# A change to a kernel

A Trainium2 kernel in raw Bass. Each change is traced through the code before it is run; then its result is given, and at the end why.

## The inputs

From the reference program:

~~~python
D_MODEL = 1024
BATCH = 1
SEQ = 512
DEPTH = 2
N_MIXERS = 2
N_A = (DEPTH + 1) // 2
N_B = DEPTH // 2
SSM_EXPAND = 2
D_INNER = SSM_EXPAND * D_MODEL
SSM_HEAD_DIM = 64
SSM_HEADS = D_INNER // SSM_HEAD_DIM
SSM_GROUPS = 8
SSM_HPG = SSM_HEADS // SSM_GROUPS
SSM_STATE = 128
CONV_K = 4
CONV_DIM = D_INNER + 2 * SSM_GROUPS * SSM_STATE
SSM_IN_DIM = D_INNER + CONV_DIM + SSM_HEADS
NORM_GROUP = D_INNER // SSM_GROUPS
CHUNK = 128
DT_MIN = 0.001
DT_MAX = 0.1
MLA_HEADS = 16
Q_LORA = 384
KV_LORA = 256
QK_NOPE = 64
QK_ROPE = 32
V_DIM = 64
QK_DIM = QK_NOPE + QK_ROPE
MLA_IN_DIM = Q_LORA + KV_LORA + QK_ROPE
ROPE_THETA = 10000.0
Q_BLOCK = 128
D_FF = 2816
EPS = 1e-6
DEPTH_2 = 1
HEAD_DIM = 64
BLOCK = 128
SWA_Q_HEADS = 8
SWA_KV_HEADS = 2
SWA_GROUP = SWA_Q_HEADS // SWA_KV_HEADS
WINDOW = 128
SWA_WIDTH = SWA_Q_HEADS * HEAD_DIM
KV_WIDTH = SWA_KV_HEADS * HEAD_DIM
LRU_WIDTH = D_MODEL // 4
LRU_BLOCKS = 8
LRU_BLOCK_W = LRU_WIDTH // LRU_BLOCKS
CONV_WIDTH = 4
LRU_C = 8.0
def setup_inputs(seed=0):
    out = dict(first_inputs(seed))
    for name, value in second_inputs(seed + 1).items():
        if name != "x":
            out[name + "_2"] = value
    return out
def setup_inputs(seed=0):
    import zlib
    import numpy as np
    out = dict(_drawn_inputs(seed))
    spreads = {}
    factors = {'mla_q_a_norm': 5.921,
     'mla_kv_a_norm': 3.462,
     'mla_q_norm': 5.507,
     'mla_k_norm': 5.454,
     'lru_ba_2': 64.0,
     'lru_bx_2': 50.66,
     'b_router_group_2': 18.292,
     'b_router_expert_2': 53.933,
     'norm_ffn_2': 2.84,
     'sinks_2': 3.836,
     'conv_b_2': 5.262}
    for name, (base, spread) in spreads.items():
        noise = np.random.default_rng([zlib.crc32(name.encode()), seed]).standard_normal(out[name].shape)
        drawn = base * np.exp(spread * noise) if base else spread * noise
        out[name] = jnp.asarray(drawn.astype(out[name].dtype))
    for name, factor in factors.items():
        out[name] = (out[name] * factor).astype(out[name].dtype)
    return out
~~~

## The kernel

This version passes the check below. Parts that the changes do not touch are left out, as marked.

~~~python
import concourse.bass as bass
import concourse.mybir as mybir
from concourse.alu_op_type import AluOpType as ALU
F32 = mybir.dt.float32
F32R = mybir.dt.float32r
I32 = mybir.dt.int32
ACT = mybir.ActivationFunctionType
AX = mybir.AxisListType.X
P = 128
T = 512
NT = T // P
D = 1024
KD = D // P
# ... lines 14 to 20 left out
CONV_TILES = CONV_DIM // P
# ... lines 22 to 30 left out
N_GROUPS, PER_GROUP, N_EXPERTS, D_EXPERT = 4, 4, 16, 256
NL = N_GROUPS + N_EXPERTS
LRU_C = 8.0
EXTRA = 7
BLOCKS = N_EXPERTS + EXTRA
# ... lines 36 to 43 left out
def span(n):
    return slice(n * P, (n + 1) * P)
def flat(t):
    return t.rearrange("p a b -> p (a b)")
SHARED = {}
for shared, names in (("lru scalar", ("w hi by scalar", "lru u", "lru gate a", "lru gate x", "lru a", "lru a2", "lru tanh", "root", "gelu")),
                      ("lru vector", ("lru margin", "lru conv", "log a", "gated x", "one less a2", "lru", "lam", "decay rate", "csp", "slopes")),
# ... lines 51 to 59 stand in the diff
                      ("head scalar", ("sq q", "sq k", "v stored", "rr log", "rr")),
                      ("head vector", ("sums", "normal")),
                      ("expert load 0", ("acs load 0",)),
                      ("expert load 1", ("acs load 1",)),
                      ("expert load 2", ("acs stored",)),
                      ("expert load 3", ("load first rows",)),
                      ("column", ("mod", "cols", "rounded", "end set", "decay set"))):
# ... lines 67 to 72 left out
        self.te, self.ve, self.ae, self.ge, self.se = nc.tensor, nc.vector, nc.scalar, nc.gpsimd, nc.sync
        self.base = (nc.sbuf_base + 63) // 64 * 64
# ... lines 75 to 82 left out
    def up(self, name, key, by=1):
        sem = self.sem(name)
        name, full = SHARED.get(name, name), name
        self.counts[name] += by
        self.seen[full, key] = self.counts[name]
        return sem, by
    def at(self, name, key):
        sem = self.sem(name)
        if self.values:
            return sem, self.values[name, key]
        return sem, 1
    def last(self, name):
        return self.sem(name), self.counts[SHARED.get(name, name)]
    def sb(self, name, shape, dt=F32):
        size = 4
        for n in shape[1:]:
            size *= n
        if size >= 1024:
            self.base = (self.base + 63) // 64 * 64
        self.n_names += 1
        t = self.nc.alloc_sbuf_tensor_at(f"{name}_{self.n_names}", list(shape), dt, offset=self.base)
        self.base += (size + 31) // 32 * 32
        assert self.base <= self.nc.sbuf_usable_end, (name, self.base)
        return t
    def sb_both(self, name, shape):
        at = self.base
        rounded = self.sb(name, shape, F32R)
        self.base = at
# ... lines 111 to 127 left out
        for half in range(2):
# ... lines 129 to 163 left out
    for stage, units in (("ffn00", ffn(0, 0)), ("ssm", ssm), ("ffn01", ffn(0, 1)), ("ffn10", ffn(1, 0)), ("mla", mla),
                         ("ffn11", ffn(1, 1)), ("mixer", mixer), ("moe", moe)):
# ... lines 166 to 176 left out
    ge = k.ge
# ... lines 178 to 181 left out
    ae = k.ae
    ae.wait_ge(*k.at(f"load {u % SLOTS}", u))
    ae.activation(k.w_hi[:, u % SLOTS, :], k.raw[:, u % SLOTS, :], ACT.Copy).then_inc(*k.up("w hi by scalar", u))
def split_vector(k, u):
    if u < len(k.units):
        k.ve.wait_ge(*k.at("w hi by scalar" if u in k.by_scalar else "w hi", u))
        k.ve.tensor_tensor(k.w_lo[:, u % SLOTS, :], k.raw[:, u % SLOTS, :], k.w_hi[:, u % SLOTS, :].bitcast(F32), ALU.subtract).then_inc(*k.up("split", u))
def block(k, u, b, bank, x, first, stop):
    te = k.te
    x_hi, x_lo = x
    hi, lo = k.w_hi[:, u % SLOTS, span(b)], k.w_lo[:, u % SLOTS, span(b)]
# ... lines 193 to 195 left out
def matmul_unit(k, u, banks, rhs, start=True, stop=True):
    te = k.te
    _, kt, mt = k.units[u]
    te.wait_ge(*k.at("split", u))
    for m, b in enumerate(banks):
        for n in range(kt):
            ins = block(k, u, n * mt + m, b, rhs(n), start and n == 0, stop and n == kt - 1)
# ... lines 203 to 214 stand in the diff
        if between:
            between(n)
SHIFTED = ("mixer", "moe")
def gain(k, stage, m):
    return k.col("norm_w", NORM_AT[stage] * KD + m)
def norm_tensor(k, stage):
    te = k.te
    te.wait_ge(*k.at("summed", (stage, KD - 1)))
# ... lines 223 to 225 left out
def inverse_rms_scalar(k, stage, n, bank):
    ae = k.ae
    ae.wait_ge(*k.at("ones read", stage))
    ae.activation(k.nr[:, :], k.bank[bank][:, :], ACT.Ln, bias=k.eps[:, 0:1], scale=1.0 / n).then_inc(*k.up("log", stage))
    ae.wait_ge(*k.last("log"))
    ae.activation(k.nr[:, :], k.nr[:, :], ACT.Exp, scale=-0.5).then_inc(*k.up("inverse rms", stage))
# ... lines 232 to 234 left out
    ve = k.ve
# ... lines 236 to 246 left out
def norm_scalar(k, stage, shift, between=None):
    ae = k.ae
# ... lines 249 to 258 left out
def residual_vector(k, tag, m, bank, gate, following=None, rows=None):
    ve = k.ve
# ... lines 261 to 269 left out
    ve = k.ve
# ... lines 271 to 276 left out
    ve.tensor_tensor(k.nacc[:, :], k.nacc[:, :], k.nsq[:, m % 2, :], ALU.add).then_inc(*k.up("summed", (following, m)))
def residual_scalar(k, tag, m, following):
    ae = k.ae
# ... lines 280 to 287 left out
    rows = [("norm_w", d["norm_w"].rearrange("a b (k p) -> (a b k) p", p=P), 48),
            ("ssm_conv_b", d["ssm_conv_b"].rearrange("a (k p) -> (a k) p", p=P), 32),
            ("ssm_norm_w", d["ssm_norm_w"].rearrange("a (k p) -> (a k) p", p=P), 16),
            ("q_a", d["mla_q_a_norm"].rearrange("a (k p) -> (a k) p", p=P), 3),
            ("kv_a", d["mla_kv_a_norm"].rearrange("a (k p) -> (a k) p", p=P), 2),
            ("norm_mix", d["norm_mix_2"].rearrange("a (k p) -> (a k) p", p=P), 8),
# ... lines 294 to 304 left out
    k.col_at, placed = {}, []
# ... lines 306 to 314 left out
    sb = k.sb
    k.bank = [k.nc.alloc_psum_tensor(f"bank{b}", [P, T], F32) for b in range(8)]
    k.x = sb("x", [P, KD, T])
    k.h_at = k.base
    k.h_hi = sb("h_hi", [P, KD, T], F32R)
    k.h_lo = sb("h_lo", [P, KD, T], F32R)
    k.h_end = k.base
    k.ring_at = k.base
# ... lines 323 to 331 left out
    k.ident = sb("ident", [P, P])
# ... lines 333 to 337 left out
    k.cols = sb("cols", [P, 3, P])
    k.eps = sb("eps", [P, 1])
# ... lines 340 to 351 left out
    k.base = k.stage_at
def setup_pool(k):
    ge = k.ge
# ... lines 355 to 362 left out
    ge.affine_select(out=k.ident[:, :], in_=k.ident[:, :], compare_op=ALU.not_equal, fill=1.0, base=0, pattern=[[-1, P]],
                     channel_multiplier=1).then_inc(*k.up("const", "ident"))
    ge.affine_select(out=k.causal01[:, :], in_=k.causal01[:, :], compare_op=ALU.is_ge, fill=0.0, base=0, pattern=[[1, P]],
                     channel_multiplier=-1).then_inc(*k.up("const", "causal01"))
    for n, sign in ((1, -1), (3, 1)):
        ge.affine_select(out=masks[:, span(n)], in_=masks[:, span(n)], compare_op=ALU.is_ge, fill=NEG, base=0, pattern=[[-sign, P]],
                         channel_multiplier=sign).then_inc(*k.up("const", "masks"))
    split_pool(k, 0, 2)
def setup_sync(k):
    for tt in range(NT):
        k.se.dma_start(k.xn[:, tt, :], k.d["x"][0, span(tt), :]).then_inc(*k.up("load x", tt, 16))
def setup_scalar(k, placed):
    ae = k.ae
    ae.wait_ge(*k.at("const", "table"))
    for t, r, n, ap in placed:
        first = (t, r) == (0, 0)
        ae.dma_start(k.table[r:r + n, t, :], ap).then_inc(*k.up("load first rows" if first else "load table", "all", 16))
# ... lines 380 to 388 stand in the diff
    ae.wait_ge(*k.at("cols", "eps"))
def column_scalar(k):
    ae = k.ae
    ae.wait_ge(*k.at("cols", "rest"))
    ae.activation(k.c_act[:, :], k.col("c", 0, KD), ACT.Silu).then_inc(*k.up("c act", "c"))
def small_loads(k):
    ae = k.ae
# ... lines 396 to 399 left out
def setup_tensor(k):
    te = k.te
    te.wait_ge(*k.at("load first rows", "all"))
    te.wait_ge(*k.at("const", "ident"))
    te.transpose(k.bank[7][:, 0:FIRST_ROWS], k.table[0:FIRST_ROWS, 0, :], k.ident[0:FIRST_ROWS, 0:FIRST_ROWS]).then_inc(*k.up("turned", "first rows"))
# ... lines 405 to 408 left out
    te = k.te
    if m >= 4:
        te.wait_ge(*k.at("x", ("setup", m - 4)))
    for tt in range(NT):
        ins = te.transpose(k.bank[3 + m % 4][:, span(tt)], k.xn[:, tt, span(m)], k.ident[:, :])
    ins.then_inc(*k.up("turned", ("x", m)))
def column_tensor(k):
    te = k.te
# ... lines 417 to 419 left out
        ins = te.transpose(k.bank[6][:, span(t)], k.table[:, t, :], k.ident[:, :])
    ins.then_inc(*k.up("turned", "table"))
def setup_vector(k):
    ve = k.ve
    masks = k.masks
    ve.memset(k.eps[:, :], EPS).then_inc(*k.up("cols", "eps"))
    ve.memset(k.nacc[:, :], 0.0).then_inc(*k.up("summed", "setup"))
    ve.wait_ge(*k.at("const", "masks"))
    ve.tensor_copy(k.ident_r[:, :], k.ident[:, :]).then_inc(*k.up("rounded", "ident"))
    ve.tensor_copy(k.ones_r[:, :], k.ones[:, :]).then_inc(*k.up("rounded", "ones"))
    ve.tensor_copy(k.causal_r[:, :], masks[:, 0:5 * P]).then_inc(*k.up("rounded", "masks"))
# ... lines 431 to 457 stand in the diff
    ve.tensor_copy(k.cols[:, 0, FIRST_ROWS:P], k.bank[6][:, FIRST_ROWS:P]).then_inc(*k.up("cols", "rest"))
    ve.tensor_copy(flat(k.cols[:, 1:3, :]), k.bank[6][:, P:3 * P]).then_inc(*k.up("cols", "rest"))
NEXT = {"setup": "ffn00", "ffn00": "ssm", "ssm": "ffn01", "ffn01": "ffn10", "ffn10": "mla", "mla": "ffn11", "ffn11": "mixer",
        "mixer": "moe"}
def ffn_tiles(k, with_mod):
    k.base = k.mod_end_at if with_mod else k.stage_at
# ... lines 464 to 479 left out
    u0 = k.unit_at[stage]
    split_pool(k, u0 + 2, u0 + 2 * HALF_UNITS + 2)
def ffn_tensor(k, stage):
    te = k.te
    for half in range(2):
        u0, down = ffn_units(k, stage, half)
# ... lines 486 to 525 left out
def ffn_scalar(k, stage, mod_tiles=None):
    ae = k.ae
    for half in range(2):
        u0, down = ffn_units(k, stage, half)
# ... lines 530 to 551 left out
def gate_hi_scalar(k, stage, half, j, down):
    ae = k.ae
# ... lines 554 to 556 left out
    ae.activation(k.g_hi[:, j, :], k.prod[:, :], ACT.Copy).then_inc(*k.up("g hi", (stage, half, j)))
def ffn_vector(k, stage, mod_tiles=None):
    ve = k.ve
    for half in range(2):
        u0, down = ffn_units(k, stage, half)
        for j in range(HALF_FF):
# ... lines 563 to 570 left out
            elif half == 0:
                ve.wait_ge(*k.at("inverse rms", stage))
            ve.wait_ge(*k.at("unit", u0 + 2 * j))
# ... lines 574 to 580 stand in the diff
        gate_lo_vector(k, stage, half, HALF_FF - 1)
        if mod_tiles:
# ... lines 583 to 592 left out
    ve = k.ve
# ... lines 594 to 599 left out
    ve = k.ve
# ... lines 601 to 605 left out
    k.base = k.stage_at
# ... lines 607 to 613 left out
    ae = k.ae
    if (tiles, j) != ((0, 1), 0):
        before = (tiles, j - 1) if j else ((tiles[0] - 2, tiles[1] - 2), HALF_FF)
# ... lines 617 to 622 left out
    ve = k.ve
# ... lines 624 to 630 left out
    te = k.te
    te.wait_ge(*k.at("mod added", ((6, 7), HALF_FF)))
    for n in range(first, last):
        ins = te.matmul(k.bank[7 if n < MOD_EARLY else 0][:, n:n + 1], k.mod_acc[:, span(n)], k.ones[:, 0:1], start=True, stop=True)
    ins.then_inc(*k.up("mod summed", last))
def mod_take_vector(k, first, last):
    ve = k.ve
# ... lines 638 to 640 left out
    ve = k.ve
# ... lines 642 to 649 left out
    te = k.te
# ... lines 651 to 654 left out
def projection_vector(k, tag, u0, gate, bank=lambda m: DOWN_BANKS[m % 2]):
# ... lines 656 to 664 left out
    ae = k.ae
# ... lines 666 to 668 left out
    ae.activation(e, e, ACT.Exp, scale=-1.0).then_inc(*k.up("softplus a", (key, 1)))
# ... lines 670 to 672 left out
    ve = k.ve
# ... lines 674 to 685 left out
    sb = k.sb
    k.base = k.stage_at
# ... lines 688 to 707 left out
    rows = lambda t: flat(t)[0:SSM_HEADS, :]
# ... lines 709 to 734 left out
        before = (g, c - 2) if c >= 2 else (g - 1, c + 2)
# ... lines 736 to 741 left out
    ge = k.ge
# ... lines 743 to 745 left out
    ge.affine_select(out=k.pick[:, :], in_=k.pick[:, :], compare_op=ALU.not_equal, fill=1.0, base=-(P - 1), pattern=[[0, P]],
                     channel_multiplier=1).then_inc(*k.up("pick", 1))
# ... lines 748 to 774 left out
    ge = k.ge
# ... lines 776 to 781 left out
    te = k.te
    u0 = k.unit_at["ssm"]
# ... lines 784 to 792 left out
        ins = te.transpose(k.bank[5][:, P + c * SSM_HEADS:P + (c + 1) * SSM_HEADS], k.acs_t[:, span(c)], k.ident[0:SSM_HEADS, 0:SSM_HEADS])
# ... lines 794 to 842 left out
    te = k.te
# ... lines 844 to 854 left out
        ins = block(k, u, n, SSM_OUT_BANKS[m], (k.y_hi[:, t, :], k.y_lo[:, t, :]), t == 0, t == 2 * KD - 1)
# ... lines 856 to 858 left out
    te = k.te
    grp = k.grp[:, g % 2]
    if g or c:
        before = (g, c - 1) if c else (g - 1, NT - 1)
# ... lines 863 to 873 left out
    te = k.te
# ... lines 875 to 885 left out
        ins = te.matmul(o, k.xdt[:, h, :], k.lt[:, h, :], start=c == 0, stop=True)
# ... lines 887 to 892 left out
    ae, d = k.ae, k.d
    u0 = k.unit_at["ssm"]
# ... lines 895 to 962 left out
    u0 = ssm_unit(k, GROUPS, 0)
# ... lines 964 to 966 left out
    ae = k.ae
# ... lines 968 to 970 left out
    ae = k.ae
# ... lines 972 to 976 left out
def ssm_take_scalar(k, g, n):
    ae = k.ae
# ... lines 979 to 981 left out
    else:
# ... lines 983 to 985 left out
        ae.activation(k.conv[:, n % 2, :], k.u[:, n % 2, CONV_K - 1:], ACT.Identity, bias=k.col("ssm_conv_b", tile),
                      scale=k.col("ssm_conv_w", CONV_TILES * 3 + tile)).then_inc(*k.up("conv tap", (g, n)))
def ssm_silu_scalar(k, g, n):
    ae = k.ae
# ... lines 990 to 997 left out
    ve = k.ve
    u0 = k.unit_at["ssm"]
# ... lines 1000 to 1006 left out
        rows = slice(e * HEAD_P, (e + 1) * HEAD_P)
# ... lines 1008 to 1043 left out
    u0 = ssm_unit(k, GROUPS, 0)
# ... lines 1045 to 1080 left out
    ve = k.ve
# ... lines 1082 to 1094 left out
    ve = k.ve
# ... lines 1096 to 1101 left out
        ins = ve.scalar_tensor_tensor(k.conv[:, b, :], k.u[:, b, i:i + T], k.col("ssm_conv_w", CONV_TILES * i + tile), k.conv[:, b, :], ALU.mult, ALU.add)
        ins.then_inc(*(k.up("conv", (g, n)) if i == CONV_K - 2 else k.up("conv step", (g, n, i))))
def ssm_seg_vector(k, g, c):
    ve = k.ve
# ... lines 1106 to 1113 left out
    ve = k.ve
# ... lines 1115 to 1133 left out
    ve = k.ve
# ... lines 1135 to 1144 left out
    ve = k.ve
# ... lines 1146 to 1154 left out
    ve = k.ve
# ... lines 1156 to 1159 left out
class RowAttention:
# ... lines 1161 to 1197 left out
    def scores_tensor(self, key, banks, q, kk, extra, before=None):
        k, te = self.k, self.k.te
# ... lines 1200 to 1209 left out
    def scores_vector(self, key, turn, banks, scale, sink=None):
        k, ve = self.k, self.k.ve
# ... lines 1212 to 1222 left out
    def weights_scalar(self, key, turn, banks, scale, sink=None, before=None, before_banks=3):
        k, ae = self.k, self.k.ae
# ... lines 1225 to 1227 left out
        for b, tiles in enumerate(self.score_banks()):
            for i, j, n, at in tiles:
                ae.activation(self.prob[:, turn, self.prob_at(i):self.prob_at(i) + n * P], k.bank[banks[b]][:, at:at + n * P], ACT.Exp, scale=scale,
                              bias=self.less[:, turn, i:i + 1], accum_out=self.total[:, turn, i:i + 1]).then_inc(*k.up("weights", (key, b)))
# ... lines 1232 to 1234 left out
        k, ve = self.k, self.k.ve
# ... lines 1236 to 1244 left out
        k, ge = self.k, self.k.ge
# ... lines 1246 to 1250 left out
        k, ve = self.k, self.k.ve
# ... lines 1252 to 1255 left out
    def turn_tensor(self, key, turn, b, bank, normal="normal weights"):
        k, te = self.k, self.k.te
        te.wait_ge(*k.at(normal, key))
        for j, i0, n, at in self.turn_banks()[b]:
# ... lines 1260 to 1267 left out
        k, ae = self.k, self.k.ae
# ... lines 1269 to 1271 left out
        k, ve = self.k, self.k.ve
# ... lines 1273 to 1276 left out
        k, te = self.k, self.k.te
# ... lines 1278 to 1527 left out
def mla_vector(k):
# ... lines 1529 to 1562 left out
    for h in range(MLA_HEADS + 1):
# ... lines 1564 to 1580 left out
        if h and h % 2 == 0:
            pair = h // 2 - 1
# ... lines 1583 to 1638 left out
def mla_normalise_vector(k, h):
    ve = k.ve
    by = lambda n, width: k.rr[:, n * NT:(n + 1) * NT].unsqueeze(2).broadcast_to([P, NT, width])
# ... lines 1642 to 1859 left out
def mixer_values_tensor(k, s):
# ... lines 1861 to 1864 left out
    pair = s // 2
# ... lines 1866 to 1951 left out
def mixer_step_scalar(k, s):
# ... lines 1953 to 1963 left out
    if s >= 2 and s % 2:
        pair = (s - 2) // 2
# ... lines 1966 to 2167 left out
def y_scale_vector(k, name):
    ve = k.ve
    k0, n = Y_PARTS[name]
    ve.wait_ge(*k.at("inverse rms", name))
# ... lines 2172 to 2177 left out
def y_lo_vector(k, m):
    k.ve.wait_ge(*k.at("y hi", m))
    k.ve.tensor_tensor(k.y_lo[:, m, :], k.nht[:, m % 2, :], k.y_hi[:, m, :].bitcast(F32), ALU.subtract).then_inc(*k.up("y lo", m))
EXTRAS_AT = [3 * n + 2 for n in range(EXTRA)]
PLACE_OF = [N_EXPERTS + EXTRAS_AT.index(b) if b in EXTRAS_AT else b - sum(e < b for e in EXTRAS_AT) for b in range(BLOCKS)]
UNITS_USED = [(0, i) for i in range(4)]
for _b in range(1, BLOCKS):
    UNITS_USED += [(_b, i) for i in range(4)] + [(_b - 1, 4), (_b - 1, 5)]
UNITS_USED += [(BLOCKS - 1, 4), (BLOCKS - 1, 5)]
# ... lines 2187 to 2192 stand in the diff
    k.e_lo, k.e_raw = k.sb_both("e_lo", [P, RING, UNIT])
    k.e_hi = sb("e_hi", [P, RING, UNIT], F32R)
    k.gate_row = sb("gate_row", [P, D])
    k.final_row = sb("final_row", [P, D])
# ... lines 2197 to 2219 left out
    k.over = sb("over", [P, BLOCKS + 1])
    k.list_i = sb("list_i", [P, BLOCKS + 1], I32)
    k.choice_i = sb("choice_i", [P, BLOCKS + 1], I32)
# ... lines 2223 to 2229 stand in the diff
    k.base = k.h_at
# ... lines 2231 to 2251 stand in the diff
    k.ht_lo = sb("ht_lo", [P, 2, 2 * P], F32R)
    k.ht_exact = sb("ht_exact", [P, 2, 2 * P])
# ... lines 2254 to 2257 left out
def moe_load(k, b, i, expert):
    se, d, n = k.se, k.d, TURN[b, i]
    if n >= RING:
        used, part = UNITS_USED[n - RING]
        se.wait_ge(*(k.at("gate up", (used, part // 2)) if part < 4 else k.at("expert down", (used, part))))
    raw = k.e_raw[:, n % RING, :]
    if i < 4:
        rows = d[("w_gate_2", "w_up_2")[i % 2]][0, expert, :, :].rearrange("o (p k) m -> p (o k) m", k=KD)[:, i // 2 * 4:i // 2 * 4 + 4, :]
        se.dma_start(raw.rearrange("p (k m) -> p k m", k=4), rows).then_inc(*k.up(f"expert load {n % RING}", (b, i), 16))
    else:
        se.dma_start(raw, d["w_down_2"][0, expert, (i - 4) * P:(i - 3) * P, :].rearrange("o p m -> p (o m)")).then_inc(*k.up(f"expert load {n % RING}", (b, i), 16))
def moe_sync(k):
# ... lines 2270 to 2272 left out
    expert = {b: slice(PLACE_OF[b], PLACE_OF[b] + 1) for b in range(BLOCKS) if b not in EXTRAS_AT}
# ... lines 2274 to 2294 left out
def moe_split_scalar(k, b, i):
    ae, n = k.ae, TURN[b, i]
    ae.wait_ge(*k.at(f"expert load {n % RING}", (b, i)))
    ae.activation(k.e_hi[:, n % RING, :], k.e_raw[:, n % RING, :], ACT.Copy).then_inc(*k.up("expert hi by scalar", (b, i)))
def moe_split_vector(k, b, i):
    if b in EXTRAS_AT:
        return
    ve, n = k.ve, TURN[b, i]
    ve.wait_ge(*k.at("expert hi by scalar" if n < 4 else "expert hi", (b, i)))
    ve.tensor_tensor(k.e_lo[:, n % RING, :], k.e_raw[:, n % RING, :], k.e_hi[:, n % RING, :].bitcast(F32), ALU.subtract).then_inc(*k.up("expert lo", (b, i)))
def moe_pool(k):
# ... lines 2306 to 2313 left out
    for m in range(KD):
        ge.tensor_scalar(k.gate_diag[:, m, :], k.ident[:, :], k.mod[:, 40 + m:41 + m], None, ALU.mult).then_inc(*k.up("diagonal", m))
    ge.wait_ge(*k.at("h turned", (NT - 1, 1)))
    ge.memset(k.rows[:, :, :], 0.0).then_inc(*k.up("rows set", 0))
    ge.wait_ge(*k.at("placed", "rows"))
# ... lines 2319 to 2322 left out
    ge.wait_ge(*k.at("expert lo", (0, 3)))
    for n in range(4, RING):
        moe_split_pool(k, *UNITS_USED[n])
    for n in range(RING, len(UNITS_USED)):
# ... lines 2327 to 2329 left out
        moe_split_pool(k, b, i)
        if i == 5:
# ... lines 2332 to 2341 stand in the diff
        k.ge.indirect_dma_start(k.rows_out[:, :], bass.IndirectOffsetOnAxis(k.choice_i[:, PLACE_OF[b]:PLACE_OF[b] + 1], 0), k.yo[:, b % 2, :], None,
                                bounds_check=2 * T - 1, oob_is_err=False).then_inc(*k.up(f"rows stored {b % 2}", b, 16))
def moe_rows_pool(k, b):
    if b < BLOCKS:
# ... lines 2346 to 2384 left out
def moe_down_tensor(k, b):
# ... lines 2386 to 2392 stand in the diff
            n = TURN[b, 4 + m] % RING
            if half == 0:
                te.wait_ge(*unit_ready(k, b, 4 + m))
            if b in EXTRAS_AT:
                ins = te.matmul(out, k.ht_exact[:, b % 2, span(m)], k.e_raw[:, n, cols], start=m == 0, stop=m == 1)
# ... lines 2398 to 2402 left out
            if half or m:
                ins.then_inc(*k.up("expert down", (b, 4 + m) if half else (b, "half")))
def moe_tensor(k):
    te, u0 = k.te, k.unit_at["moe"]
    norm_tensor(k, "moe")
    te.wait_ge(*k.at("split", u0))
# ... lines 2409 to 2414 left out
    moe_turn_h_tensor(k, 0, 0)
    te.wait_ge(*k.at("logits", "moe"))
    for tt in range(NT):
        ins = te.transpose(k.bank[0][:, tt * NL:(tt + 1) * NL], k.logits_t[:, span(tt)], k.ident[0:NL, 0:NL])
    ins.then_inc(*k.up("turned", "logits"))
# ... lines 2420 to 2425 stand in the diff
    te.matmul(bank[:, 0:NT * N_EXPERTS], k.causal01_r[:, :], flat(k.both[:, :, :]), start=True, stop=False)
    for tt in range(NT - 1):
        te.matmul(bank[:, (tt + 1) * N_EXPERTS:NT * N_EXPERTS].rearrange("p (a b) -> p a b", b=N_EXPERTS), k.ones_r[:, :],
                  k.both[:, tt, :].unsqueeze(1).broadcast_to([P, NT - 1 - tt, N_EXPERTS]), start=False, stop=tt == NT - 2)
# ... lines 2430 to 2440 stand in the diff
        ins = te.matmul(k.bank[HIDDEN_BANK][:, 0:BLOCKS + 1], k.row_one[:, n, :], k.block_token[:, n, :], start=n == 0, stop=n == 2 * NT - 1)
# ... lines 2442 to 2458 stand in the diff
        moe_gate_up_tensor(k, b)
        if b + 1 < BLOCKS:
# ... lines 2461 to 2466 stand in the diff
        for m in range(2):
# ... lines 2468 to 2473 stand in the diff
        te.wait_ge(*k.at("route", "logits"))
    if (i, half) == (NT - 1, 1):
        te.wait_ge(*k.at("h natural", (0, 0)))
    for m in range(4 * half, 4 * half + 4):
        out = k.bank[NATURAL_BANKS[half][i]][:, span(m % 4)]
# ... lines 2479 to 2489 stand in the diff
        ae.wait_ge(*k.at("rows turned", (b, j)))
        rows = k.xt_exact if b in EXTRAS_AT else k.xt_hi
        ae.activation(rows[:, 4 * j:4 * j + 4, :], k.bank[TURNED_BANKS[j]][:, :].rearrange("p (a b) -> p a b", a=4), ACT.Copy).then_inc(*k.up("rows hi", (b, j)))
def moe_out_scalar(k, b):
# ... lines 2494 to 2496 left out
    for half in range(2):
        ae.wait_ge(*k.at("expert down", (b, 5) if half else (b, "half")))
        if b == 0 and half == 0:
            ae.wait_ge(*k.at("placed", "weights"))
        ae.activation(k.yo[:, b % 2, half * T:(half + 1) * T], k.bank[OUT_BANKS[half]][:, :], ACT.Copy, scale=k.slot_weight[:, PLACE_OF[b]:PLACE_OF[b] + 1]).then_inc(*k.up("expert out", (b, half)))
def moe_scalar(k):
# ... lines 2503 to 2506 left out
    ae.dma_start(k.final_row[:, :], d["norm_final_2"].partition_broadcast(P)).then_inc(*k.up("load final", "all", 16))
# ... lines 2508 to 2511 left out
    for i in range(NT):
        tt = natural_tile(k, i)
        moe_natural_scalar(k, i, 1)
        ae.wait_ge(*k.at("h natural", (i, 1)))
        ae.dma_start(k.rows_in[span(tt), :], k.h_rows[:, tt, :]).then_inc(*k.up("h stored", "all", 16))
        if i == 0:
            moe_split_scalar(k, 0, 1)
    for name in ("group", "expert"):
# ... lines 2520 to 2534 stand in the diff
        if b:
            ae.wait_ge(*k.at("expert prod", b - 1))
        ae.activation(k.eact[:, :], k.bank[UP_GATE_BANKS[b % 2]][:, 0:D_EXPERT], ACT.Silu).then_inc(*k.up("expert act", b))
        if b + 1 < BLOCKS:
# ... lines 2539 to 2541 left out
        ae.wait_ge(*k.at("hidden turned", b))
        hidden = k.ht_exact if b in EXTRAS_AT else k.ht_hi
        ae.activation(hidden[:, b % 2, :], k.bank[HIDDEN_BANK][:, 0:2 * P], ACT.Copy).then_inc(*k.up("hidden hi", b))
    moe_out_scalar(k, BLOCKS - 1)
# ... lines 2546 to 2554 stand in the diff
    tt = natural_tile(k, i)
# ... lines 2556 to 2558 left out
    dealt = k.h_rows[:, tt, :].rearrange("p (k m a) -> p m k a", k=KD, m=KD)[:, half * 4:half * 4 + 4]
# ... lines 2560 to 2570 stand in the diff
    ve = k.ve
    shape = [P, NT, 4]
# ... lines 2573 to 2632 left out
def overflow_vector(k):
    ve = k.ve
    ends = k.more[:, 1, :]
    wide_more = [P, EXTRA, N_EXPERTS]
    ve.tensor_tensor(k.extra_of[:, :, :], ends.unsqueeze(1).broadcast_to(wide_more), k.extra[:, :].unsqueeze(2).broadcast_to(wide_more), ALU.is_le).then_inc(*k.up("overflow", "passed"))
    ve.wait_ge(*k.last("overflow"))
    ve.tensor_reduce(k.more[:, 3, 0:EXTRA], k.extra_of[:, :, :], AX, ALU.add).then_inc(*k.up("overflow", "sum"))
    ve.wait_ge(*k.last("overflow"))
    ve.tensor_scalar(k.more[:, 3, 0:EXTRA], k.more[:, 3, 0:EXTRA], float(N_EXPERTS - 1), None, ALU.min).then_inc(*k.up("overflow", "least"))
    ve.wait_ge(*k.last("overflow"))
    ve.tensor_copy(k.extra_i[:, :], k.more[:, 3, 0:EXTRA]).then_inc(*k.up("overflow", "experts"))
def lists_vector(k):
    ve = k.ve
    row_shape, block_shape = [P, NT * 2, P], [P, NT * 2, BLOCKS + 1]
    ve.wait_ge(*k.at("const", "token"))
    ve.wait_ge(*k.last("slots"))
    ve.tensor_scalar(k.in_block_i[:, :], k.slot_i[:, :], P - 1, None, ALU.bitwise_and).then_inc(*k.up("placed", "in block i"))
    ve.tensor_scalar(k.block_i[:, :], k.slot_i[:, :], 7, None, ALU.logical_shift_right).then_inc(*k.up("placed", "block i"))
    ve.wait_ge(*k.last("placed"))
# ... lines 2652 to 2658 stand in the diff
    ve.tensor_tensor(k.block_token[:, :, :], k.block_one[:, :, :], flat(k.token[:, :, :]).unsqueeze(2).broadcast_to(block_shape),
                     ALU.mult).then_inc(*k.up("placed", "block token"))
    for half in range(2):
# ... lines 2662 to 2667 stand in the diff
    ve.wait_ge(*k.last("placed"))
    ve.scalar_tensor_tensor(k.list_i[:, :], place, 2.0 * T, k.over[:, :], ALU.add, ALU.add).then_inc(*k.up("placed", "rows"))
    ve.tensor_scalar(k.choice_i[:, :], place, 2.0 * T, None, ALU.add).then_inc(*k.up("placed", "choices"))
def slot_weights_vector(k):
# ... lines 2672 to 2675 left out
    ve.tensor_copy(hi, k.weight[:, :, :]).then_inc(*k.up("placed", "weight hi"))
    ve.wait_ge(*k.last("placed"))
    ve.tensor_tensor(lo, k.weight[:, :, :], hi.bitcast(F32), ALU.subtract).then_inc(*k.up("placed", "weight lo"))
    ve.wait_ge(*k.last("placed"))
    for part in range(2):
        ve.tensor_tensor(by_tile(k.block_weight[:, :, part, :]), by_tile(k.block_one[:, :, :]),
                         k.weight_parts[:, part, :, :].bitcast(F32).rearrange("p c t -> p t c").unsqueeze(3).broadcast_to([P, NT, 2, BLOCKS + 1]),
                         ALU.mult).then_inc(*k.up("placed", "block weight"))
def take_weights_vector(k):
    ve = k.ve
    hi, lo = (k.bank[SPARE_BANK][:, part * (BLOCKS + 1):(part + 1) * (BLOCKS + 1)] for part in range(2))
    ve.wait_ge(*k.at("listed", "weights"))
    ve.tensor_copy(k.slot_weight[:, :], hi).then_inc(*k.up("placed", "weights hi"))
    ve.wait_ge(*k.last("placed"))
    ve.tensor_tensor(k.slot_weight[:, :], k.slot_weight[:, :], lo, ALU.add).then_inc(*k.up("placed", "weights"))
# ... lines 2691 to 2714 left out
def moe_rows_lo_vector(k, b):
    ve = k.ve
    if b in EXTRAS_AT:
        return
    for j in range(2):
        ve.wait_ge(*k.at("rows hi", (b, j)))
        ve.tensor_tensor(k.xt_lo[:, 4 * j:4 * j + 4, :], k.bank[TURNED_BANKS[j]][:, :].rearrange("p (a b) -> p a b", a=4),
                         k.xt_hi[:, 4 * j:4 * j + 4, :].bitcast(F32), ALU.subtract).then_inc(*k.up("rows lo", (b, j)))
def moe_vector(k):
# ... lines 2724 to 2735 left out
    choice_less_vector(k)
# ... lines 2737 to 2749 stand in the diff
                moe_split_vector(k, b + 1, i)
        ve.wait_ge(*k.at("expert act", b))
# ... lines 2752 to 2757 stand in the diff
        if b not in EXTRAS_AT:
            ve.wait_ge(*k.at("hidden hi", b))
# ... lines 2760 to 2780 stand in the diff
    plan(k)
    setup_tiles(k)
    placed = tables(k)
    setup_sync(k)
    setup_pool(k)
    setup_scalar(k, placed)
# ... lines 2787 to 2852 left out
~~~

## The check

Each version is built for the chip and then run in the instruction-level simulator with its race detector on. The run must end, and the outputs must be finite and agree with the reference within bounds. A version can fail by a data race, a semaphore race, a deadlock, NaN or inf, wrong values, a read of memory that it has not written, or a refusal by the build. The simulator fills memory that was never written with NaN and refuses most reads of bytes that still belong to an earlier tile. The race detector takes semaphore waits and drains, with what follows from them, as order. Queue order serves between TensorE's matmuls and transposes, except in the row-tile case below; on another engine it does not order a compute instruction's write after an earlier compute instruction's read, whatever the distance. It also counts as data races, when nothing orders them, two engines on one PSUM bank and 32-partition quadrant, reads included; two matmuls from different row tiles of one tiling mode into one bank and quadrant; and two Pool instructions in which different Q7 cores both read or both write the same 16 partitions, the cores being counted from each operand's start partition. A wait on an engine's compute instruction covers its earlier compute instructions. Most reads of SBUF or PSUM bytes last written under another tensor's name are refused, padding included.

## Change 1, to the kernel above

~~~diff
--- before.py
+++ after.py
@@ -51,9 +51,9 @@
                       ("logs", ("softplus a", "log")),
                       ("set", ("const", "gates set", "window set", "pick", "rotate")),
                       ("lists", ("angle", "logits")),
-                      ("expert tensor", ("h turned", "ranked", "listed", "x turned", "gate row", "rows turned", "gate up", "hidden turned", "expert down")),
-                      ("expert scalar", ("expert hi by scalar", "h natural", "x natural", "expert act", "rows hi", "hidden hi", "expert out", "gate natural", "combined a", "y square",
-                                         "y log", "y rms")),
+                      ("expert tensor", ("h turned", "ranked", "listed", "y summed", "gate row", "rows turned", "gate up", "hidden turned", "expert down")),
+                      ("expert scalar", ("expert hi by scalar", "h natural", "expert act", "rows hi", "hidden hi", "expert out", "gate natural", "combined a", "y square",
+                                         "y eps", "y log", "y rms")),
                       ("expert vector", ("route", "slots", "overflow", "choice", "placed", "gate diag", "expert lo", "expert prod", "rows lo", "hidden lo", "combined",
                                          "y sum", "y final")),
                       ("row scores", ("top", "less", "sum")),
@@ -203,12 +203,12 @@
     ins.then_inc(*k.up("unit", u))
 def first_units(k, stage, us, banks, between=None):
     te = k.te
-    for u in us:
-        te.wait_ge(*k.at("split", u))
     for n in range(KD):
         te.wait_ge(*k.at("h hi", (stage, n)))
         te.wait_ge(*k.at("h lo", (stage, n)))
         for u, b in zip(us, banks):
+            if n == 0:
+                te.wait_ge(*k.at("split", u))
             ins = block(k, u, n, b, k.h(n), n == 0, n == KD - 1)
             if n == KD - 1:
                 ins.then_inc(*k.up("unit", u))
@@ -380,9 +380,10 @@
     exp_tables(k)
     ae.wait_ge(*k.at("cols", "first"))
     for m in range(KD):
+        ae.wait_ge(*k.at("turned", ("x", m)))
+        ae.activation(k.h_hi[:, m, :], k.bank[3 + m % 4][:, :], ACT.Copy, scale=gain(k, "ffn00", m)).then_inc(*k.up("h hi", ("ffn00", m)))
+    for m in range(KD):
         ae.wait_ge(*k.at("x", ("setup", m)))
-        ae.activation(k.h_hi[:, m, :], k.x[:, m, :], ACT.Copy, scale=gain(k, "ffn00", m)).then_inc(*k.up("h hi", ("ffn00", m)))
-    for m in range(KD):
         if m >= 2:
             ae.wait_ge(*k.at("summed", ("ffn00", m - 2)))
         ae.activation(k.nsq[:, m % 2, :], k.x[:, m, :], ACT.Square).then_inc(*k.up("square", ("ffn00", m)))
@@ -431,27 +432,24 @@
     ve.wait_ge(*k.at("turned", "first rows"))
     ve.tensor_copy(k.cols[:, 0, 0:FIRST_ROWS], k.bank[7][:, 0:FIRST_ROWS]).then_inc(*k.up("cols", "first"))
     ve.wait_ge(*k.last("cols"))
-    for m in range(KD + 1):
-        if m == 0:
-            setup_take_vector(k, 0)
-        if m + 1 < KD:
-            setup_take_vector(k, m + 1)
+    for m in range(KD):
+        ve.wait_ge(*k.at("h hi", ("ffn00", m)))
+        ve.scalar_tensor_tensor(k.h_lo[:, m, :], k.bank[3 + m % 4][:, :], gain(k, "ffn00", m), k.h_hi[:, m, :].bitcast(F32), ALU.mult,
+                                ALU.subtract).then_inc(*k.up("h lo", ("ffn00", m)))
         if m < 2:
             split_vector(k, m)
-        if m < KD:
-            ve.wait_ge(*k.at("h hi", ("ffn00", m)))
-            ve.scalar_tensor_tensor(k.h_lo[:, m, :], k.x[:, m, :], gain(k, "ffn00", m), k.h_hi[:, m, :].bitcast(F32), ALU.mult,
-                                    ALU.subtract).then_inc(*k.up("h lo", ("ffn00", m)))
+        if m:
+            setup_take_vector(k, m - 1)
+    setup_take_vector(k, KD - 1)
     split_vector(k, 2)
+    split_vector(k, 3)
     for m in range(KD):
         ve.wait_ge(*k.at("square", ("ffn00", m)))
         ve.wait_ge(*k.last("summed"))
         ve.tensor_tensor(k.nacc[:, :], k.nacc[:, :], k.nsq[:, m % 2, :], ALU.add).then_inc(*k.up("summed", ("ffn00", m)))
 def setup_take_vector(k, m):
     ve = k.ve
-    ve.wait_ge(*k.at("turned", ("x", m)))
     ve.tensor_copy(k.x[:, m, :], k.bank[3 + m % 4][:, :]).then_inc(*k.up("x", ("setup", m)))
-    ve.wait_ge(*k.last("x"))
 def column_vector(k):
     ve = k.ve
     ve.wait_ge(*k.at("turned", "table"))
@@ -574,7 +572,8 @@
             if half or j:
                 ve.wait_ge(*k.last("prod"))
             ve.tensor_tensor(k.act[:, :], k.bank[GATE_BANKS[j % 2]][:, :], k.nr[:, :], ALU.mult).then_inc(*k.up("scaled gate", (stage, half, j)))
-            split_vector(k, u0 + 2 * j + 3)
+            if (stage, half, j) != ("ffn00", 0, 0):
+                split_vector(k, u0 + 2 * j + 3)
             if mod_tiles:
                 mod_add(k, mod_tiles[half], j, half)
         gate_prod_vector(k, stage, half, HALF_FF - 1, u0)
@@ -2187,6 +2186,7 @@
 TURN = {unit: n for n, unit in enumerate(UNITS_USED)}
 TURNED_BANKS, UP_GATE_BANKS, HIDDEN_BANK, OUT_BANKS, SPARE_BANK = (0, 1), (2, 3), 4, (5, 6), 7
 NATURAL_BANKS = (3, 4, 5, 6), (1, 2, 0, 3)
+LAST_BANKS = ((0, 1), (2, 3), (HIDDEN_BANK, SPARE_BANK), OUT_BANKS)
 def moe_tiles(k):
     sb = k.sb
     k.base = k.stage_at
@@ -2223,7 +2223,7 @@
     k.slot_weight = sb("slot_weight", [P, BLOCKS + 1])
     k.weight = sb("weight", [P, 2, NT])
     k.weight_parts = sb("weight_parts", [P, 2, 2, NT], F32R)
-    k.y_ss = sb("y_ss", [P, NT])
+    k.y_ss = sb("y_ss", [P, 2, NT])
     k.y_rr = sb("y_rr", [P, NT])
     k.base = k.stage_at
     k.picked = sb("picked", [P, NT * 2, D])
@@ -2231,21 +2231,18 @@
     k.rows = sb("rows", [P, 3, D])
     k.xt_hi = sb("xt_hi", [P, KD, P], F32R)
     k.xt_lo = sb("xt_lo", [P, KD, P], F32R)
-    yo_at = k.base
     k.yo = sb("yo", [P, 2, D])
     k.xt_exact = sb("xt_exact", [P, KD, P])
     assert k.base <= k.h_end
-    k.base = yo_at
+    k.base = k.ring_at
+    k.h_rows = sb("h_rows", [P, NT, D])
     k.row_one = sb("row_one", [P, NT * 2, P], F32R)
     k.block_one = sb("block_one", [P, NT * 2, BLOCKS + 1])
     k.block_token = sb("block_token", [P, NT * 2, BLOCKS + 1], F32R)
     k.block_weight = sb("block_weight", [P, NT * 2, 2, BLOCKS + 1], F32R)
-    k.base = k.ring_at
-    k.h_rows = sb("h_rows", [P, NT, D])
-    k.x_rows = sb("x_rows", [P, NT, D])
-    k.base -= 2 * D * 4
+    k.base = k.ring_at + (NT + 2) * D * 4
     k.causal01_r = sb("causal01_r", [P, P], F32R)
-    k.base += (D - P) * 4
+    k.base = k.ring_at + (NT + 3) * D * 4
     k.gate_diag = sb("gate_diag", [P, KD, P])
     k.base = k.norm_at
     k.ht_hi = sb("ht_hi", [P, 2, 2 * P], F32R)
@@ -2332,10 +2329,6 @@
             moe_store_pool(k, b - 2)
     for b in (BLOCKS - 2, BLOCKS - 1):
         moe_store_pool(k, b)
-    for tt in range(NT):
-        a, b = k.picked[:, 2 * tt, :], k.picked[:, 2 * tt + 1, :]
-        ge.wait_ge(*k.at(f"picked {tt}", 0))
-        ge.tensor_tensor(a, a, b, ALU.add).then_inc(*k.up("pair", tt))
 def moe_store_pool(k, b):
     if b >= 0:
         k.ge.wait_ge(*k.at("expert out", (b, 1)))
@@ -2386,7 +2379,7 @@
     te = k.te
     te.wait_ge(*hidden_ready(k, b))
     for half in range(2):
-        te.wait_ge(*(k.at("expert out", (b - 1, half)) if b else k.at("x natural", 2 * NT - 2 + half)))
+        te.wait_ge(*(k.at("expert out", (b - 1, half)) if b else k.at("gate natural", half)))
         out = k.bank[OUT_BANKS[half]][:, :]
         cols = slice(half * T, (half + 1) * T)
         for m in range(2):
@@ -2420,6 +2413,7 @@
     for i in range(1, NT):
         moe_turn_h_tensor(k, i, 0)
     moe_turn_h_tensor(k, 0, 1)
+    moe_turn_h_tensor(k, 1, 1)
     te.wait_ge(*k.at("const", "causal r"))
     te.wait_ge(*k.at("route", "both"))
     bank = k.bank[SPARE_BANK]
@@ -2430,11 +2424,8 @@
     for tt in range(NT):
         ins = te.matmul(bank[:, NT * N_EXPERTS:(NT + 1) * N_EXPERTS], k.ones_r[:, :], k.both[:, tt, :], start=tt == 0, stop=tt == NT - 1)
     ins.then_inc(*k.up("ranked", 0))
-    for i in range(1, NT):
+    for i in range(2, NT):
         moe_turn_h_tensor(k, i, 1)
-    for n in range(6):
-        te.wait_ge(*(k.at("x natural", n - 2) if n >= 2 else k.at("h natural", (2 + n, 0))))
-        moe_turn_x_tensor(k, n)
     te.wait_ge(*k.at("placed", "block token"))
     for n in range(2 * NT):
         te.wait_ge(*k.at("placed", ("row one", n // NT)))
@@ -2442,17 +2433,10 @@
     ins.then_inc(*k.up("listed", "rows"))
     for half in range(2):
         te.wait_ge(*k.at("diagonal", 4 * half + 3))
-        te.wait_ge(*k.at("x natural", 4 + half))
+        te.wait_ge(*k.at("h natural", (2 + half, 0)))
         for m in range(4):
             ins = te.matmul(k.bank[OUT_BANKS[half]][:, span(m)], k.ones[:, :], k.gate_diag[:, 4 * half + m, :], start=True, stop=True)
         ins.then_inc(*k.up("gate row", half))
-    te.wait_ge(*k.at("placed", "block weight"))
-    for n in range(2 * NT):
-        ins = te.matmul(bank[:, 0:2 * (BLOCKS + 1)], k.row_one[:, n, :], flat(k.block_weight[:, n, :, :]), start=n == 0, stop=n == 2 * NT - 1)
-    ins.then_inc(*k.up("listed", "weights"))
-    for n in range(6, 2 * NT):
-        te.wait_ge(*k.at("gate natural", n - 6))
-        moe_turn_x_tensor(k, n)
     te.wait_ge(*k.at("h natural", (NT - 1, 1)))
     moe_turn_rows_tensor(k, 0)
     for b in range(BLOCKS):
@@ -2461,6 +2445,11 @@
             moe_turn_rows_tensor(k, b + 1)
         if b:
             moe_down_tensor(k, b - 1)
+        else:
+            te.wait_ge(*k.at("placed", "block weight"))
+            for n in range(2 * NT):
+                ins = te.matmul(bank[:, 0:2 * (BLOCKS + 1)], k.row_one[:, n, :], flat(k.block_weight[:, n, :, :]), start=n == 0, stop=n == 2 * NT - 1)
+            ins.then_inc(*k.up("listed", "weights"))
         te.wait_ge(*k.at("expert prod", b))
         if b:
             te.wait_ge(*hidden_ready(k, b - 1))
@@ -2468,6 +2457,13 @@
             ins = te.transpose(k.bank[HIDDEN_BANK][:, span(m)], k.hid[:, span(m)], k.ident[:, :])
         ins.then_inc(*k.up("hidden turned", b))
     moe_down_tensor(k, BLOCKS - 1)
+    for tt in range(NT):
+        moe_turn_x_tensor(k, tt)
+    for tt in range(NT):
+        te.wait_ge(*k.at("combined", (tt, "gate")))
+        for half in range(2):
+            ins = te.matmul(k.bank[LAST_BANKS[tt][half]][:, :], k.ident[:, :], k.picked[:, 2 * tt, half * T:(half + 1) * T], start=False, stop=True)
+        ins.then_inc(*k.up("y summed", tt))
 def moe_turn_h_tensor(k, i, half):
     te, tt = k.te, natural_tile(k, i)
     if (i, half) == (2, 1):
@@ -2479,11 +2475,13 @@
         te.matmul(out, k.h_hi[:, m, span(tt)], k.ident_r[:, :], start=True, stop=False)
         ins = te.matmul(out, k.h_lo[:, m, span(tt)], k.ident_r[:, :], start=False, stop=True)
     ins.then_inc(*k.up("h turned", (i, half)))
-def moe_turn_x_tensor(k, n):
+def moe_turn_x_tensor(k, tt):
     te = k.te
-    for m in range(n % 2 * 4, n % 2 * 4 + 4):
-        ins = te.transpose(k.bank[OUT_BANKS[n % 2]][:, span(m % 4)], k.x[:, m, span(n // 2)], k.ident[:, :])
-    ins.then_inc(*k.up("x turned", n))
+    for half in range(2):
+        if tt == NT - 1:
+            te.wait_ge(*k.at("expert out", (BLOCKS - 1, half)))
+        for m in range(4 * half, 4 * half + 4):
+            te.matmul(k.bank[LAST_BANKS[tt][half]][:, span(m % 4)], k.x[:, m, span(tt)], k.ident[:, :], start=True, stop=False)
 def moe_rows_hi_scalar(k, b):
     ae = k.ae
     for j in range(2):
@@ -2520,15 +2518,11 @@
         ae.wait_ge(*k.at("choice", (name, "less top")))
         ae.activation(k.e4[:, :, :] if name == "expert" else k.w4[:, :, :], k.e4[:, :, :] if name == "expert" else k.w4[:, :, :], ACT.Exp).then_inc(*k.up("route exp", name))
     ae.preload_act_table(ACT.Silu)
-    for n in range(6):
-        moe_x_scalar(k, n)
-        if n == 2 or n == 4:
-            moe_split_scalar(k, 0, 1 + n // 2)
+    moe_split_scalar(k, 0, 2)
+    moe_split_scalar(k, 0, 3)
     for half in range(2):
         ae.wait_ge(*k.at("gate row", half))
         ae.copy(k.gate_row[:, half * T:(half + 1) * T], k.bank[OUT_BANKS[half]][:, :]).then_inc(*k.up("gate natural", half))
-    for n in range(6, 2 * NT):
-        moe_x_scalar(k, n)
     moe_rows_hi_scalar(k, 0)
     for b in range(BLOCKS):
         ae.wait_ge(*k.at("gate up", (b, 1)))
@@ -2546,9 +2540,6 @@
     exp_tables(k)
     for tt in range(NT):
         moe_last_scalar(k, tt)
-def moe_x_scalar(k, n):
-    k.ae.wait_ge(*k.at("x turned", n))
-    k.ae.copy(k.x_rows[:, n // 2, n % 2 * T:(n % 2 + 1) * T], k.bank[OUT_BANKS[n % 2]][:, :]).then_inc(*k.up("x natural", n))
 def natural_tile(k, i):
     return (k.unit_at["moe"] + 1 + i) % NT
 def moe_natural_scalar(k, i, half):
@@ -2560,11 +2551,15 @@
     k.ae.copy(dealt, k.bank[NATURAL_BANKS[half][i]][:, :].rearrange("p (m a k) -> p m k a", m=4, k=KD)).then_inc(*k.up("h natural", (i, half)))
 def moe_last_scalar(k, tt):
     ae = k.ae
-    a, b = k.picked[:, 2 * tt, :], k.picked[:, 2 * tt + 1, :]
-    ae.wait_ge(*k.at("combined", (tt, "x")))
-    ae.activation(b, a, ACT.Square, accum_out=k.y_ss[:, tt:tt + 1]).then_inc(*k.up("y square", tt))
-    ae.wait_ge(*k.at("y square", tt))
-    ae.activation(k.y_rr[:, tt:tt + 1], k.y_ss[:, tt:tt + 1], ACT.Ln, bias=k.eps[:, 0:1], scale=1.0 / D).then_inc(*k.up("y log", tt))
+    b = k.picked[:, 2 * tt + 1, :]
+    ae.wait_ge(*k.at("y summed", tt))
+    for half in range(2):
+        ae.activation(b[:, half * T:(half + 1) * T], k.bank[LAST_BANKS[tt][half]][:, :], ACT.Square, scale=D ** -0.5,
+                      accum_out=k.y_ss[:, half, tt:tt + 1]).then_inc(*k.up("y square", (tt, half)))
+    ae.wait_ge(*k.at("y square", (tt, 0)))
+    ae.activation(k.y_ss[:, 0, tt:tt + 1], k.y_ss[:, 0, tt:tt + 1], ACT.Identity, bias=k.eps[:, 0:1]).then_inc(*k.up("y eps", tt))
+    ae.wait_ge(*k.at("y eps", tt))
+    ae.activation(k.y_rr[:, tt:tt + 1], k.y_ss[:, 1, tt:tt + 1], ACT.Ln, bias=k.y_ss[:, 0, tt:tt + 1]).then_inc(*k.up("y log", tt))
     ae.wait_ge(*k.at("y log", tt))
     ae.activation(k.y_rr[:, tt:tt + 1], k.y_rr[:, tt:tt + 1], ACT.Exp, scale=-0.5).then_inc(*k.up("y rms", tt))
 def route_top_vector(k, name, out, x, top):
@@ -2652,7 +2647,6 @@
     ve.tensor_copy(k.block_f[:, :], k.block_i[:, :]).then_inc(*k.up("placed", "block"))
     ve.tensor_copy(k.in_block[:, :], k.in_block_i[:, :]).then_inc(*k.up("placed", "in block"))
     ve.wait_ge(*k.last("placed"))
-    ve.wait_ge(*k.at("h turned", (NT - 1, 1)))
     ve.tensor_tensor(k.block_one[:, :, :], k.each_row[:, 0:BLOCKS + 1].unsqueeze(1).broadcast_to(block_shape),
                      k.block_f[:, :].unsqueeze(2).broadcast_to(block_shape), ALU.is_equal).then_inc(*k.up("placed", "block one"))
     ve.wait_ge(*k.last("placed"))
@@ -2662,6 +2656,7 @@
         part = slice(half * NT, (half + 1) * NT)
         ve.tensor_tensor(k.row_one[:, part, :], k.each_row[:, :].unsqueeze(1).broadcast_to([P, NT, P]),
                          k.in_block[:, part].unsqueeze(2).broadcast_to([P, NT, P]), ALU.is_equal).then_inc(*k.up("placed", ("row one", half)))
+    overflow_vector(k)
     ve.wait_ge(*k.at("listed", "rows"))
     place = k.bank[HIDDEN_BANK][:, 0:BLOCKS + 1]
     ve.tensor_scalar(k.over[:, :], place, -float(T), -float(T), ALU.is_ge, ALU.mult).then_inc(*k.up("placed", "over"))
@@ -2737,13 +2732,11 @@
     moe_split_vector(k, 0, 0)
     slots_vector(k)
     lists_vector(k)
+    for i in range(1, 4):
+        moe_split_vector(k, 0, i)
+    moe_rows_lo_vector(k, 0)
     choice_vector(k)
     slot_weights_vector(k)
-    for i in range(1, 4):
-        moe_split_vector(k, 0, i)
-    overflow_vector(k)
-    take_weights_vector(k)
-    moe_rows_lo_vector(k, 0)
     for b in range(BLOCKS):
         if b + 1 < BLOCKS:
             for i in range(4):
@@ -2752,6 +2745,8 @@
         if b:
             ve.wait_ge(*k.at("hidden turned", b - 1))
         ve.tensor_tensor(k.hid[:, :], k.eact[:, :], k.bank[UP_GATE_BANKS[b % 2]][:, D_EXPERT:2 * D_EXPERT], ALU.mult).then_inc(*k.up("expert prod", b))
+        if b == 0:
+            take_weights_vector(k)
         if b + 1 < BLOCKS:
             moe_rows_lo_vector(k, b + 1)
         moe_split_vector(k, b, 4)
@@ -2760,21 +2755,23 @@
             ve.tensor_tensor(k.ht_lo[:, b % 2, :], k.bank[HIDDEN_BANK][:, 0:2 * P], k.ht_hi[:, b % 2, :].bitcast(F32), ALU.subtract).then_inc(*k.up("hidden lo", b))
         moe_split_vector(k, b, 5)
     ve.wait_ge(*k.at("load final", "all"))
+    ve.wait_ge(*k.at("gate natural", 1))
     for tt in range(NT):
-        a = k.picked[:, 2 * tt, :]
-        ve.wait_ge(*k.at("pair", tt))
-        ve.wait_ge(*k.at("gate natural", 1))
+        a, b = k.picked[:, 2 * tt, :], k.picked[:, 2 * tt + 1, :]
+        ve.wait_ge(*k.at(f"picked {tt}", 0))
+        ve.tensor_tensor(a, a, b, ALU.add).then_inc(*k.up("combined", (tt, "pair")))
+        ve.wait_ge(*k.last("combined"))
         ve.tensor_tensor(a, a, k.gate_row[:, :], ALU.mult).then_inc(*k.up("combined", (tt, "gate")))
-        ve.wait_ge(*k.last("combined"))
-        ve.tensor_tensor(a, a, k.x_rows[:, tt, :], ALU.add).then_inc(*k.up("combined", (tt, "x")))
         if tt:
             moe_last_vector(k, tt - 1)
     moe_last_vector(k, NT - 1)
 def moe_last_vector(k, tt):
     ve = k.ve
-    a, b = k.picked[:, 2 * tt, :], k.picked[:, 2 * tt + 1, :]
     ve.wait_ge(*k.at("y rms", tt))
-    ve.scalar_tensor_tensor(b, a, k.y_rr[:, tt:tt + 1], k.final_row[:, :], ALU.mult, ALU.mult).then_inc(*k.up("y final", tt))
+    for half in range(2):
+        cols = slice(half * T, (half + 1) * T)
+        ve.scalar_tensor_tensor(k.picked[:, 2 * tt + 1, cols], k.bank[LAST_BANKS[tt][half]][:, :], k.y_rr[:, tt:tt + 1], k.final_row[:, cols], ALU.mult,
+                                ALU.mult).then_inc(*k.up("y final", tt))
 def build(nc, ins, out, values):
     k = Kernel(nc, ins, out, values)
     k.before = {following: stage for stage, following in NEXT.items()}
~~~

### Trace

1. The diff in order.
- SHARED drops "x turned" and "x natural", and adds "y summed" and "y eps".
- `first_units` waits for `split` per unit at n == 0.
- Setup takes h_hi and h_lo straight from banks 3..6, delays the copy to `k.x`, and adds `split_vector(k, 3)`; `ffn_vector` skips that split once.
- `LAST_BANKS` is new and `y_ss` becomes [P, 2, NT].
- `row_one` and the `block_*` tiles move to the ring region, and `x_rows` goes.
- Pool's "pair" adds go to VectorE.
- `moe_down_tensor` for b = 0 waits on "gate natural".
- `moe_turn_h_tensor(1, 1)` moves earlier, and the weights matmul moves into b == 0.
- x is transposed into `LAST_BANKS` at the end, and an identity matmul of `picked` adds onto it.
- Scalar and vector tails read PSUM; `overflow_vector`, the splits, `rows_lo` and `take_weights` move.

2. Setup banks. Scalar h_hi m reads bank 3+m%4 after "turned" m. Vector h_lo m waits "h hi" m, then takes m-1. For m = 4 the bank is 3 again: `te.wait_ge(*k.at("x", ("setup", m - 4)))` waits for take 0, which follows h_lo 0 on VectorE, and h_lo 0 waited for h_hi 0. All readers of bank 3 are thus done before transpose 4, and scalar h_hi 4 follows it. The last trip is h_lo 7, take 6, take 7, and no two engines meet there. The removed "turned" wait is implied by the "h hi" wait.

3. Could it deadlock? h_hi 5 needs turned 5, hence x 1, which vector issues in trip 2 after h hi 2. No cycle appears. Later readers of `k.x` on VectorE are behind `square` 7, and scalar waited for x 7 before that.

4. `first_units`: does unit 0 now start before take 7? Its banks and the waits of `column_tensor` (bank 6) are left out. The printed lines show no conflict, and no fault is claimed. Split 3 needs "w hi" 3; its producer is also left out.

5. Space. The h region holds rows 3, xt_hi 1, xt_lo 1, yo 2 and xt_exact 1, in units of 4096 B: 8 units, equal to h_hi plus h_lo (2 × 16384 B). In the ring, h_rows takes units 0..3 and row_one takes unit 4. block_one is 8·24·4 = 768 B, block_token 768 B and block_weight 1536 B, so 3072 B fit in unit 5. causal01_r starts at unit 6 and gate_diag at unit 7. There is no overlap.

6. Who writes row_one and block_* first? VectorE, in `lists_vector` and, for block_weight, in `slot_weights_vector`, after routing that depends on the last ring matmul's logits. The dropped "h turned" wait protected h_lo, which these tiles no longer cover. What TensorE reads of them is written under its own name before TensorE reads it.

7. Moved weights. TensorE waits "placed block weight" after gate-up of block 0. VectorE reaches `slot_weights_vector` without needing expert prod 0, and takes the weights after prod 0. TensorE issues the weights matmul before its own "expert prod" wait, so this cannot lock. Scalar's "placed weights" wait stands before expert out 0. `moe_rows_lo_vector(k, 0)` needs "rows hi" 0, whose chain runs through list, gather and turn, all fed by earlier vector work.

8. Banks of the tail.
- tt 0 uses 0 and 1, read last by rows hi/lo of 22, which gate-up 22 consumes.
- tt 1 uses 2 and 3, closed by expert prod 22.
- tt 2 uses 4 and 7: 4 is read by hidden hi/lo 22 (the body of `hidden_ready` is left out), and 7 by take_weights, covered by expert prod 1.
- tt 3 uses 5 and 6, closed by `te.wait_ge(*k.at("expert out", (BLOCKS - 1, half)))`.

9. Accumulation in the tail. For tt = 0, half = 0, `moe_turn_x_tensor` runs m = 0, 1, 2, 3: `te.matmul(k.bank[LAST_BANKS[tt][half]][:, span(m % 4)], ..., start=True, stop=False)`. These write columns 0..127, 128..255, 256..383 and 384..511 of bank 0, on all 128 partitions. Then `te.matmul(..., k.ident, k.picked[...], start=False, stop=True)` covers columns 0..511. Does it add everywhere?

10. The Trainium skill's page on PSUM states that a matmul with the first flag clears the written bits of the whole 2 KiB bank on the quadrants it writes, whichever columns it covers, while data stay. So:
- m = 0 sets bits 0..127;
- m = 1 clears all, then sets 128..255;
- m = 2 clears all, then sets 256..383;
- m = 3 clears all, then sets 384..511.

At the `start=False` matmul only columns 384..511 have the bit. There x plus picked is formed. In columns 0..383 the matmul overwrites and x is lost.

11. Does another line restore it? None between: "combined gate" is only a wait, and the interleaving of other banks touches no bits in bank 0. The same holds for all four tiles and both halves, so 768 of 1024 columns lose the residual. The older passing patterns differ: `moe_turn_h_tensor` finishes each 128-column group (hi with start, lo without) before the next start, and the rank sums start their second group only after the first has ended. The old transposes packed into one bank accumulated nothing.

12. Consequence. `moe_last_scalar` squares the bank, so the mean square is wrong for every row, and `y final` scales a bank lacking x in three quarters of its columns. The values stay finite: eps is added, and picked is finite. The whole final residual stream is missing there, far more than rounding.

13. Remaining tail. y_ss half 0 gets eps through Identity after "y square" (tt, 0). The Ln waits "y eps", which covers the second square. Scaling by D^-0.5 inside Square gives the mean. Vector reads the bank after "y rms", hence after scalar. The picked second row is read by the pair add before the square overwrites it, ordered through "combined" and "y summed". This part is sound.

14. Weighing. Unseen setup waits leave some risk of a race, but nothing printed shows one. The cleared written bits are certain on every schedule and remove x from 768 columns. The forecast is finite but wrong outputs.

Verdict before the run: it gives wrong values (chance of passing: 8 in 100).

### Result

The version failed with a data race.

~~~text
PsumBankConflict: PSUM bank conflict (core 0): PE WRITE(bank4) and the earlier Activation READ(bank4) both use PSUM bank 4, partitions 0-31, and nothing orders them: the earlier instruction is Activation instruction #1072 and engine PE is only synchronized with Activation instructions through #1071.
Prior Instruction I-24154 : ACT TensorCopy wait:S[expert_tensor]>=2 out=[dt.float32@h_rows_172_21831_set+2048:[[4096, 128], [16, 4], [128, 8], [1, 16]]] in=[dt.float32@bank4_set:[[512, 128], [128, 4], [1, 8], [8, 16]]]  update:S[expert_scalar]++1
Current Instruction I-22788 :  PE Matmult wait:S[expert_vector]>=48 out=[dt.float32@bank4_set:[[512, 128], [1, 24]]] in=[dt.float32r@block_token_175_21834_set:[[192, 128], [1, 24]], dt.float32r@row_one_173_21832_set:[[1024, 128], [1, 128]]] start_tensor_calc=True stop_tensor_calc=False tile_size=(128, 128) tile_position=(0, 0) 
~~~

## Trying a fix

The message pairs a PE write of bank 4 with the earlier Activation read #1072 of bank 4 into `h_rows`; PE is synchronized with Activation only through #1071. `NATURAL_BANKS[0][1]` is 4, so #1072 is the copy "h natural" (1, 0). The PE line is the "listed rows" matmul into `HIDDEN_BANK`, also 4, with `row_one` and `block_token`. Before the change, the x-transpose loop waited for "h natural" (2, 0) and (3, 0) first, which covered (1, 0). Deleting that loop left only the wait for (0, 0) inside `moe_turn_h_tensor`; the waits for (2, 0) and (3, 0) now follow the listing. A repair can wait for (1, 0) before the listing; this is the earliest sufficient scalar copy. Step 10 separately finds lost x columns; one start per bank is needed in `moe_turn_x_tensor`.

~~~diff
--- before.py
+++ after.py
@@ -2427,4 +2427,5 @@
     for i in range(2, NT):
         moe_turn_h_tensor(k, i, 1)
+    te.wait_ge(*k.at("h natural", (1, 0)))
     te.wait_ge(*k.at("placed", "block token"))
     for n in range(2 * NT):
@@ -2482,5 +2483,5 @@
             te.wait_ge(*k.at("expert out", (BLOCKS - 1, half)))
         for m in range(4 * half, 4 * half + 4):
-            te.matmul(k.bank[LAST_BANKS[tt][half]][:, span(m % 4)], k.x[:, m, span(tt)], k.ident[:, :], start=True, stop=False)
+            te.matmul(k.bank[LAST_BANKS[tt][half]][:, span(m % 4)], k.x[:, m, span(tt)], k.ident[:, :], start=m == 4 * half, stop=False)
 def moe_rows_hi_scalar(k, b):
     ae = k.ae
~~~

The new wait orders the bank 4 copy before the listing. That copy needs only the first-half turn, issued earlier, so no cycle should arise. In each last bank the first x matmul clears all bits; the next three find their disjoint columns clear and overwrite, and the picked matmul then adds over all 512 columns. No space or semaphore count changes. The main risk is another race from a removed or moved wait, especially among left-out lines, that the first conflict hid. Chance of passing: 79 in 100.

The patched version passed the check.

The run confirms that the patched version passes with both hunks together, though it was not run on a chip; neither hunk was tested alone, so it does not prove the start hunk necessary. The wait cures the conflict and keeps the x matmuls in the tail and the rest of the change. It gives up only listing before the (1, 0) copy ends. It could also stand just after the "block token" wait, still ahead of the list matmuls.

## Why change 1 failed

The deciding rule is the check's: two engines on one PSUM bank and quadrant need an order, reads included. Before the change, the wait of the first removed x turn gave it, since a wait on an engine's compute instruction covers its earlier compute instructions. The "placed" waits that remain order VectorE work.

The Trainium skill's PSUM page gives the same rule for the hardware: an overlap raises `PSUM_COLLISION` and mostly returns wrong read data. A write that lands first would also put list sums into `h_rows`. A chip is harmed whenever the two meet; no chip run shows it.

For the written bits, the same page's rule decides: among groups open at once on disjoint columns of one bank and quadrant, only the first matmul issued may carry the start; a group that has ended may be followed by another start.

The trace in hindsight. No step visited the removed `for n in range(6)` loop in `moe_tensor`; step 1 does not list its removal, and step 8 checks only the tail's banks. Step 14's "nothing printed shows one" is therefore false. Writing down the waits that left with `moe_turn_x_tensor(k, n)`, then asking who last read `HIDDEN_BANK`, leads through `NATURAL_BANKS = (3, 4, 5, 6), (1, 2, 0, 3)` to h natural (1, 0), which no printed TensorE wait before the list covers any more.

Steps 10 and 11 name a separate fault, and the skill's rule on written bits supports them. Its effect was not run alone, because the race stopped the failing version first. The patched version does not have it: `start=m == 4 * half` leaves one start per bank. The verdict of wrong values missed the race that the check reported.

To carry over. When a change removes a block of matmuls, list the waits that go with it and, for each PSUM bank that the next instructions on that engine write, find the last read or write by each other engine and the wait that still covers it.
